# A change to a kernel

A Trainium2 kernel in raw Bass for eight cores. Each change is traced through the code before it is run; then its result is given, and at the end why.

## The inputs

From the reference program:

~~~python
D_MODEL = 1024
BATCH = 8
SEQ = 4096
DEPTH = 2
DEC_BATCH = 8
DEC_SEQ = 64
PAST_LEN = 1024
Q_BLOCK = 128
FOX_HEADS = 8
FOX_HEAD_DIM = 64
FOX_DIM = FOX_HEADS * FOX_HEAD_DIM
CONV_DIM = 512
CONV_WIDTH = 3
GMLP_CHUNK = 128
GMLP_GROUPS = 8
GMLP_DIM = D_MODEL
GMLP_GROUP_DIM = GMLP_DIM // GMLP_GROUPS
MEM_LEN = 256
MEM_HEADS = 4
MEM_HEAD_DIM = 128
MEM_DIM = MEM_HEADS * MEM_HEAD_DIM
D_FF = ((8 * D_MODEL + 3 * 256 - 1) // (3 * 256)) * 256
N_EVEN = (DEPTH + 1) // 2
N_ODD = DEPTH // 2
DEEPNORM_ALPHA = (2 * DEPTH) ** 0.25
DEEPNORM_BETA = (8 * DEPTH) ** -0.25
LN_EPS = 1e-5
EVEN_SPLITS = (FOX_DIM, 2 * FOX_DIM, 3 * FOX_DIM, 3 * FOX_DIM + FOX_HEADS,
               3 * FOX_DIM + FOX_HEADS + CONV_DIM, 3 * FOX_DIM + FOX_HEADS + 2 * CONV_DIM)
EVEN_IN_DIM = 3 * FOX_DIM + FOX_HEADS + 3 * CONV_DIM
def setup_inputs(seed: int = 0) -> dict:
    key = jax.random.key(seed)
    ks = iter(jax.random.split(key, 40))
    nrm = lambda shape, s=1.0: jax.random.normal(next(ks), shape, jnp.float32) * s
    d = D_MODEL
    return {
        'x_prompt': nrm((BATCH, SEQ, d)),
        'x_sample': nrm((DEC_BATCH, DEC_SEQ, d)),
        'cache_fox_k': nrm((N_EVEN, DEC_BATCH, PAST_LEN, FOX_HEADS, FOX_HEAD_DIM)),
        'cache_fox_v': nrm((N_EVEN, DEC_BATCH, PAST_LEN, FOX_HEADS, FOX_HEAD_DIM)),
        'cache_fox_logf': jax.nn.log_sigmoid(nrm((N_EVEN, DEC_BATCH, PAST_LEN, FOX_HEADS)) + 2.5),
        'state_conv': nrm((N_EVEN, DEC_BATCH, CONV_WIDTH - 1, CONV_DIM), 0.5),
        'cache_mem_k': nrm((DEPTH, DEC_BATCH, MEM_LEN, MEM_HEADS, MEM_HEAD_DIM)),
        'cache_mem_v': nrm((DEPTH, DEC_BATCH, MEM_LEN, MEM_HEADS, MEM_HEAD_DIM)),
        'mem_prompt': nrm((BATCH, MEM_LEN, d)),
        'w_in_even': nrm((N_EVEN, d, EVEN_IN_DIM), d ** -0.5),
        'b_forget': jax.random.uniform(next(ks), (N_EVEN, FOX_HEADS), jnp.float32, 1.0, 4.0),
        'conv_w': nrm((N_EVEN, CONV_WIDTH, CONV_DIM), CONV_WIDTH ** -0.5),
        'w_out_even': nrm((N_EVEN, FOX_DIM + CONV_DIM, d), (FOX_DIM + CONV_DIM) ** -0.5 * DEEPNORM_BETA),
        'w_in_odd': nrm((N_ODD, d, 2 * GMLP_DIM), d ** -0.5),
        'b_in_odd': nrm((N_ODD, 2 * GMLP_DIM), 0.02),
        'gmlp_norm_g': 1.0 + nrm((N_ODD, GMLP_DIM), 0.02),
        'gmlp_norm_b': nrm((N_ODD, GMLP_DIM), 0.02),
        'gmlp_w_s': nrm((N_ODD, GMLP_GROUPS, GMLP_CHUNK, GMLP_CHUNK), GMLP_CHUNK ** -0.5),
        'gmlp_b_s': 1.0 + nrm((N_ODD, GMLP_GROUPS, GMLP_CHUNK), 0.02),
        'w_out_odd': nrm((N_ODD, GMLP_DIM, d), GMLP_DIM ** -0.5 * DEEPNORM_BETA),
        'mem_w_q': nrm((DEPTH, d, MEM_DIM), d ** -0.5),
        'mem_w_k': nrm((DEPTH, d, MEM_DIM), d ** -0.5),
        'mem_w_v': nrm((DEPTH, d, MEM_DIM), d ** -0.5),
        'mem_w_o': nrm((DEPTH, MEM_DIM, d), MEM_DIM ** -0.5 * DEEPNORM_BETA),
        'ffn_w_gate': nrm((DEPTH, d, D_FF), d ** -0.5),
        'ffn_w_up': nrm((DEPTH, d, D_FF), d ** -0.5),
        'ffn_w_down': nrm((DEPTH, D_FF, d), D_FF ** -0.5 * DEEPNORM_BETA),
        'ln_g': 1.0 + nrm((DEPTH, 3, d), 0.02),
        'ln_b': nrm((DEPTH, 3, d), 0.02),
    }
~~~

## The kernel

This version passes the check below. Parts that the changes do not touch are left out, as marked.

~~~python
import contextlib
from dataclasses import dataclass
import numpy as np
import concourse.bass as bass
import concourse.mybir as mybir
from concourse.bass_utils import run_bass_kernel_spmd
F32 = mybir.dt.float32
BF16 = mybir.dt.bfloat16
AF = mybir.ActivationFunctionType
ALU = mybir.AluOpType
NTILE = 8
SMP = 8
ALPHA = float((2 * 2) ** 0.25)
EPS = 1e-5
MSC = float(128 ** -0.5)
TOK = 4160
WSPEC = {
    'win0': (1024, 3080), 'wout0': (1024, 1024), 'win1': (1024, 2048), 'wout1': (1024, 1024),
}
for _l in range(2):
    WSPEC[f'mq{_l}'] = (1024, 512); WSPEC[f'mk{_l}'] = (1024, 512); WSPEC[f'mv{_l}'] = (1024, 512)
    WSPEC[f'mo{_l}'] = (512, 1024)
    WSPEC[f'fg{_l}'] = (1024, 2816); WSPEC[f'fu{_l}'] = (1024, 2816); WSPEC[f'fd{_l}'] = (2816, 1024)
BIG = 210944
class Counts:
    def __init__(self, known):
        self.known = known
        self.at = {}
        self.n = {}
        self.bank = {}
    def mark(self, sem, key, by):
        self.n[sem] = self.n.get(sem, 0) + by
        self.at[sem, key] = self.n[sem]
        return by
class Lane:
    def __init__(self, e, name, sems, counts):
        self.e = e
        self.name = name
        self.sems = sems
        self.counts = counts
        self.seen = {}
    def wait_ge(self, sem, key):
        if not self.counts.known:
            return
        v = self.counts.known[sem, key]
        if v > self.seen.get(sem, 0):
            self.seen[sem] = v
            self.e.wait_ge(self.sems[sem], v)
    def done(self, key):
        return self.sems[self.name], self.counts.mark(self.name, key, 1)
    def landed(self, sem, key):
        return self.sems[sem], self.counts.mark(sem, key, 16)
# ... lines 53 to 62 left out
ORDER = [0, SMP, 1, 2, 3, 4, 5, 6, 7]
GORDER = [0, 1, 2, 3, 4, 5, 6, 7, SMP]
TAG = {t: GORDER.index(t) for t in GORDER}
def cols_of(t):
    return (4096, 64) if t == SMP else (t * 512, 512)
FFN_TILES = [(i * 384, 384) for i in range(10)] + [(3840, 320)]
XSEQ = [(t, s) for t in ORDER for s in range(1 if t == SMP else 4)]
XIDX = {k: i for i, k in enumerate(XSEQ)}
XSLOT = {k: i % 2 for i, k in enumerate(XSEQ)}
STGSEQ = [(p, t, s) for t in ORDER for p in ('kt', 'vt') for s in range(1 if t == SMP else 4)]
STGIDX = {k: i for i, k in enumerate(STGSEQ)}
PIECES = [(4096, 64, SMP)] + [(t * 512 + j * 256, 256, t) for t in range(NTILE) for j in range(2)]
# ... lines 75 to 98 left out
        for k, (stage, at) in enumerate(piece_stages(u)):
            places.setdefault(max(18 if u < 3 else 0, int(begin[u] + at * turn)), []).append((begin[u] + at * turn, u, k, stage))
    for u, (_, _, t) in enumerate(PIECES[1:15], 1):
        at = max(begin[u] - 0.5 * turn, 8 * (t + 1) * (t + 2) + 4)
# ... lines 103 to 125 left out
STEPS, ATT, ATT_TAIL = attention_order()
# ... lines 127 to 129 left out
    def norm_of(i):
        at = {3: [('st', i)], 4: [('sub', i, 0)], 5: [('rs', i), ('sub', i, 1)], 6: [('mul', i, 0)], 7: [('mul', i, 1)]}
        for c in range(8):
            at.setdefault(7 + c, []).append(('aff', i, c))
        if l == 0:
            at[15] = [('sp', i)]
        else:
            for s in range(3):
                at[16 + 2 * s] = [('y', i, s)]
        return at
    for i in range(n):
        out.append(('ld', i))
        at = norm_of(i - 1) if i > 0 else {}
# ... lines 143 to 150 left out
def gmlp_order():
    out = []
    last = len(GORDER)
# ... lines 154 to 210 left out
    return out + [('free', 2)], end + [('aff', q, 1, c) for c in range(8)] + [('sp', q)]
def spread(main, fill, first):
    out = list(main[:first])
    rest = main[first:]
    done = 0
    for k, x in enumerate(rest):
        out.append(x)
        upto = (k + 1) * len(fill) // len(rest)
        for stages in fill[done:upto]:
            out += stages if isinstance(stages, list) else [stages]
        done = upto
    return out
# ... lines 223 to 229 left out
    two = lambda stages: [stages[j:j + 2] for j in range(0, len(stages), 2)]
# ... lines 231 to 236 left out
    at = first.index(('g', ('v', 0, 3)))
# ... lines 238 to 247 left out
PLAN = whole_order()
def build_once(known):
    nc = bass.Bass("TRN2", target_bir_lowering=False)
    din = lambda name, shape: nc.dram_tensor(name, list(shape), F32, kind="ExternalInput").ap()
    dout = lambda name, shape: nc.dram_tensor(name, list(shape), F32, kind="ExternalOutput").ap()
# ... lines 253 to 267 left out
    hid = lambda name, shape, dt: nc.dram_tensor(name, list(shape), dt, kind="Internal").ap()
    XD = [hid(f'x_{k}', (128, 8, TOK), F32) for k in range(4)]
    QD = hid('q_d', (128, 4, 4096), BF16); CVD = hid('cv_d', (128, 4, 4096), BF16); ATD = hid('at_d', (128, 4, 4096), BF16)
    MKD = hid('mk_d', (128, 4, 256), BF16); MVD = hid('mv_d', (128, 2, 512), BF16)
    counts = Counts(known)
    es = contextlib.ExitStack()
    with es:
        sb = lambda name, shape, dt: es.enter_context(nc.sbuf_tensor(name, list(shape), dt))
        ident = sb('ident', (128, 128), F32); ident_b = sb('ident_b', (128, 128), BF16)
        colsA = sb('colsA', (128, 96), F32); colsB = sb('colsB', (128, 44), F32)
        inv_b = sb('inv_b', (128, 128), BF16); ones_b = sb('ones_b', (128, 128), BF16)
        big = sb('big', (128, BIG // 2), BF16)
        PS = [es.enter_context(nc.psum_tensor(f'ps{i}', [128, 512], F32)) for i in range(8)]
        def view(off, shape, dt):
            n = int(np.prod(shape))
            a = big[:, off // 2: off // 2 + n] if dt == BF16 else big[:, off // 2: off // 2 + 2 * n].bitcast(F32)
            if len(shape) == 2:
                return a.rearrange("p (a b) -> p a b", a=shape[0])
            if len(shape) == 3:
                return a.rearrange("p (a b c) -> p a b c", a=shape[0], b=shape[1])
            return a
        KT = view(0, (4, 4096), BF16)
# ... lines 290 to 297 left out
        ca = [view(164352 + i * 2048, (512,), F32) for i in range(2)]
        QTst = view(168448, (4, 512), BF16); CVst = view(172544, (4, 512), BF16)
        kcs = view(176640, (8, 512), BF16)
        stg = [view(184832 + i * 2048, (512,), F32) for i in range(4)]
        sS = [view(193024 + i * 2304, (9, 64), F32) for i in range(2)]
        sP = [view(197632 + i * 1152, (9, 64), BF16) for i in range(2)]
        sR = view(199936, (64,), F32)
        tri = view(201216, (128,), F32); onesf = view(201728, (128,), F32)
        lf = view(202240, (32, 8), F32)
        biasb = [view(201216 + i * 1024, (32, 8), F32) for i in range(2)]
        ctok = view(203264, (32, 8), F32); carry = view(204288, (33, 8), F32)
        mask_b = view(205376, (128,), BF16); eight = view(205632, (128,), BF16)
        bfb = view(205888, (8,), F32); lft = view(205952, (4, 8), F32)
        ctok_s = view(206080, (9, 8), F32); carry_s = view(206400, (10, 8), F32); lf_s = view(206720, (9, 8), F32)
        bias_s = view(207040, (9, 8), F32)
        hist = view(207360, (4, 2), F32); hist_s = view(207424, (4, 2), F32)
        T2f = view(207488, (3, 8), F32)
        FR = [view(209152 + i * 64, (4, 4), F32) for i in range(2)]
        catS = view(207616, (8, 64), BF16); QS = view(208640, (4, 64), BF16)
        wout0 = view(65792, (8, 1024), BF16); mq0 = view(82176, (8, 512), BF16); mo0 = view(90368, (4, 1024), BF16)
        mkv = [view(98560 + i * 8192, (8, 512), BF16) for i in range(2)]
        norm1 = Norm((None, view(184704, (2, 256), F32)), view(186752, (512,), F32), view(188800, (512,), F32),
                     view(190848, (512,), BF16), view(191872, (512,), BF16), view(119808, (256,), F32), view(120832, (256,), F32),
                     view(121856, (256,), F32))
        catL = [view(98560 + i * 4096, (8, 256), BF16) for i in range(2)]
# ... lines 323 to 326 left out
        catA = [view(147456 + i * 4096, (4, 512), BF16) for i in range(2)]
        Pb = [view(156032 + i * 2048, (2, 512), BF16) for i in range(4)]
        aug = view(164224, (4, 384), BF16)
        QT = view(167296, (4, 512), BF16)
        QM = view(171392, (4, 256), BF16); OM = view(173440, (4, 256), BF16)
        PM = [view(175488 + i * 1024, (2, 256), BF16) for i in range(2)]
# ... lines 333 to 338 left out
        HT = view(139264, (22, 384), BF16)
# ... lines 340 to 354 left out
        UT = view(108544, (8, 512), BF16); VN = view(116736, (4, 1024), BF16); GT = view(124928, (8, 512), BF16)
# ... lines 356 to 378 left out
        wide = lambda a, k, n: a[:, 0:n].unsqueeze(1).to_broadcast([128, k, n])
        asb = lambda p: p.bitcast(BF16)
        two = lambda p, n: p[:, 0:2 * n].rearrange("p (a b) -> p a b", a=2)
# ... lines 382 to 393 left out
        sems = {n: es.enter_context(nc.semaphore('s_' + n)) for n in names}
        block = es.enter_context(nc.Block())
        def tensor_program(pe):
# ... lines 397 to 399 left out
            def claim(b, key, *by):
                for who, k in freed.get(b, ()):
                    pe.wait_ge(who, k)
                freed[b] = by
                counts.bank[key] = b
                return PS[b]
            def rotate(banks, key, *by):
                i = turn.get(banks, 0)
                turn[banks] = i + 1
                return claim(banks[i % len(banks)], key, *by)
            def chain(out, ks, lhs, rhs, first, last):
                for kc in ks:
                    i = mm(out, lhsT=lhs(kc), rhs=rhs(kc), start=(kc == first), stop=(kc == last))
                return i
            def moments(ln, n, N, banks):
                pe.wait_ge('pool', ('sum', ln))
                b6 = rotate(banks, ('mean', ln), ('dve', ('mu', ln)))
                b7 = rotate(banks, ('msq', ln), ('dve', ('var', ln)))
                mm(b6[:, 0:n], lhsT=inv_b[:, :], rhs=N.sbf[:, 0:n], start=True, stop=True)
                mm(b7[:, 0:n], lhsT=inv_b[:, :], rhs=N.qbf[:, 0:n], start=True, stop=True).then_inc(*pe.done(('st', ln)))
            ALL = tuple(range(8))
            def xpose(i, subs):
                t = ORDER[i]
                sw = 64 if t == SMP else 128
                for s in subs:
                    slot = XSLOT[t, s]
                    pe.wait_ge(f'xi{slot}', ('x', t, s))
                    for half in range(2):
                        ps = rotate(ALL, ('xin', t, s, half), ('act', ('xin', t, s, half)))
                        for q in range(4):
                            c = half * 4 + q
                            last = tr(out=ps[:, q * 128:q * 128 + sw], in_=xin[slot][0:sw, c * 128:(c + 1) * 128], identity=ident[0:sw, 0:sw])
                        last.then_inc(*pe.done(('xin', t, s, half)))
# ... lines 433 to 441 left out
            for i, t in enumerate(ORDER):
# ... lines 443 to 471 left out
                for cc in range(4):
# ... lines 473 to 477 left out
                    if cc == 0:
                        ps = rotate(ALL, ('cum', t), ('dve', ('cum', t)))
                        pe.wait_ge('dve', ('lf', t))
                        if t == SMP:
# ... lines 482 to 484 left out
                            mm(ps[0:64, 128:136], lhsT=tri[0:64, 0:64], rhs=lf_s[0:64, 8, :], start=True, stop=True)
                            mm(ps[:, 136:144], lhsT=onesf[0:64, :], rhs=lf_s[0:64, 8, :], start=True, stop=True).then_inc(*pe.done(('cum', t)))
                        else:
                            mm(ps[:, 0:32], lhsT=tri[:, :], rhs=lf[:, 4 * t:4 * t + 4, :], start=True, stop=True)
                            mm(ps[:, 32:64], lhsT=onesf[:, :], rhs=lf[:, 4 * t:4 * t + 4, :], start=True, stop=True).then_inc(*pe.done(('cum', t)))
                if t == SMP:
                    pe.wait_ge('c_kst', 0)
# ... lines 492 to 496 left out
                    for h in range(9):
                        if h < 8:
# ... lines 499 to 504 left out
                            for b in range(8):
                                mm(pa[:, b * 64:(b + 1) * 64], lhsT=KT[p0:p0 + 64, c, (23 + b) * 128:(24 + b) * 128], rhs=QS[p0:p0 + 64, c, :], start=True, stop=True)
                            mm(pb[0:64, 0:64], lhsT=KT[p0:p0 + 64, c, 3968:4032], rhs=QS[p0:p0 + 64, c, :], start=True, stop=True).then_inc(*pe.done(('ss', h)))
                        if h > 0:
                            c, e_ = (h - 1) // 2, (h - 1) % 2
                            po = rotate(ALL, ('so', h - 1), ('dve', ('scat', h - 1)))
                            pe.wait_ge('c_vc', 0)
# ... lines 512 to 514 left out
                            for b in range(9):
                                kw = 64 if b == 8 else 128
                                p = sP[(h - 1) % 2][0:kw, b, :]
                                mm(po[64 * e_:64 * e_ + 64, 0:64], lhsT=Vs[0:kw, 23 + b, (h - 1) * 64:h * 64], rhs=p, start=(b == 0), stop=(b == 8))
                            for b in range(9):
                                kw = 64 if b == 8 else 128
                                p = sP[(h - 1) % 2][0:kw, b, :]
                                last = mm(po[64 * e_:64 * e_ + 64, 64:128], lhsT=ones_b[0:kw, 0:64], rhs=p, start=(b == 0), stop=(b == 8))
                            last.then_inc(*pe.done(('so', h - 1)))
            SB = ((0, 1), (2, 3))
            FILL = (6, 7)
            hold = {}
            TAIL = (6, 7, 0, 1, 2, 3)
            def fill_bank(u, part, key, *by):
                return rotate(TAIL, key, *by) if u >= 15 else claim(6 + part, key, *by)
            def attention(it):
                kind = it[0]
                if kind == 'S':
                    g = it[1]
                    t, c, b = STEPS[g]
                    qlo = max(0, b - 4 * t) * 128
                    pair = [claim(SB[g % 2][e_], ('s', g, e_), ('act', ('exp', g, e_))) for e_ in range(2)]
                    pe.wait_ge(f'qt{c}', t)
                    for e_ in range(2):
                        p0 = e_ * 64
                        last = mm(pair[e_][:, qlo:512], lhsT=KT[p0:p0 + 64, c, b * 128:(b + 1) * 128], rhs=QT[p0:p0 + 64, c, qlo:512], start=True, stop=(b < 4 * t or qlo >= 384))
                    if b >= 4 * t and qlo < 384:
                        pe.wait_ge('dve', ('aug', t, c))
                        for e_ in range(2):
                            p0 = e_ * 64
                            last = mm(pair[e_][:, qlo:384], lhsT=eight[p0:p0 + 64, :], rhs=aug[p0:p0 + 64, c, qlo:384], start=False, stop=True)
                    last.then_inc(*pe.done(('s', g)))
                elif kind == 'PV':
                    g = it[1]
                    t, c, b = STEPS[g]
                    d = b - 4 * t
                    qlo = max(0, d) * 128
                    pe.wait_ge(*(('dve', ('mask', g)) if d >= 0 else ('act', ('exp', g, 1))))
                    first, end = b in (0, 4 * t), b in (4 * t - 1, 4 * t + 3)
                    part = 'past' if d < 0 else 'now'
                    if first:
                        claim(4, ('o', t, c), ('dve', ('evac', t, c, part)))
                    for e_ in range(2):
                        mm(PS[4][64 * e_:64 * e_ + 64, qlo:512], lhsT=Vs[:, b, c * 128 + 64 * e_:c * 128 + 64 * e_ + 64], rhs=Pb[g % 4][:, e_, qlo:512], start=first, stop=end)
                    if first:
                        claim(5, ('den', t, c), ('dve', ('rec', t, c, part)))
                    for e_ in range(2):
                        last = mm(PS[5][64 * e_:64 * e_ + 64, qlo:512], lhsT=ones_b[:, 0:64], rhs=Pb[g % 4][:, e_, qlo:512], start=first, stop=end)
                    last.then_inc(*pe.done(('pv', g)))
                elif kind == 'wo':
# ... lines 565 to 600 left out
                elif kind == 'sm':
                    _, u, h = it
                    _, n, t = PIECES[u]
                    K = memKTs0 if t == SMP else memKT0
# ... lines 605 to 610 left out
                elif kind == 'om':
                    _, u, h = it
                    _, n, t = PIECES[u]
                    V = memVs0 if t == SMP else memV0
# ... lines 615 to 715 left out
            def gated(it):
# ... lines 717 to 768 left out
                elif kind == 'sm':
                    h = it[2]
                    K = memKTs1 if t == SMP else memKT1
                    pe.wait_ge('act', ('qm1', t, h))
                    pe.wait_ge(*(('act', ('kms', 1)) if t == SMP else ('mk1', 0)))
                    for mb in range(2):
                        ps = rotate(six, ('sm1', t, h, mb), ('act', ('pm1', t, h, mb)))
                        mm(ps[:, 0:n], lhsT=K[:, h, mb * 128:(mb + 1) * 128], rhs=QMg(t)[:, h, 0:n], start=True, stop=True).then_inc(*pe.done(('sm1', t, h, mb)))
                elif kind == 'om':
                    h = it[2]
                    V = memVs1 if t == SMP else memV1
# ... lines 780 to 805 left out
        def scalar_program(act):
            bank = lambda key: PS[counts.bank[key]]
            run = act.e.activation
            def stage(key, n_rows):
                i = STGIDX[key]
                act.wait_ge('pe', key)
                if key[0] == 'vt':
                    act.wait_ge('dve', key)
                if i >= 4:
                    act.wait_ge(f'so{i % 4}', STGSEQ[i - 4])
                act.e.copy(out=stg[i % 4][0:n_rows, :], in_=bank(key)[0:n_rows, :]).then_inc(*act.done(key))
            def square(ln, m, n, x, N, prior):
                act.wait_ge('dve', ('res', ln, m))
                if m >= 2:
                    act.wait_ge('pool', ('qa', ln, max(1, m - 2)))
                elif prior is not None:
                    act.wait_ge('pool', ('sum', prior))
                run(out=N.sq[m % 2][:, 0:n], in_=x[:, m, 0:n], func=AF.Square).then_inc(*act.done(('sq', ln, m)))
            def deviation(ln, n, N):
                act.wait_ge('dve', ('var', ln))
                run(out=N.rstd[:, 0:n], in_=N.var[:, 0:n], func=AF.Ln, bias=EPS).then_inc(*act.done(('lnv', ln)))
                act.wait_ge('act', ('lnv', ln))
                run(out=N.rstd[:, 0:n], in_=N.rstd[:, 0:n], func=AF.Exp, scale=-0.5).then_inc(*act.done(('rstd', ln)))
            def affine(ln, n, x, l, k, c):
                act.wait_ge('dve', ('nrm', ln, c // 4))
                run(out=x[:, c, 0:n], in_=x[:, c, 0:n], func=AF.Identity, bias=lnb(l, k, c), scale=lng(l, k, c)).then_inc(*act.done(('aff', ln, c)))
            def evict_x(i, subs):
                t = ORDER[i]
                sw = 64 if t == SMP else 128
                for s in subs:
                    for half in range(2):
                        act.wait_ge('pe', ('xin', t, s, half))
                        if i > 0:
                            act.wait_ge('x0s', ORDER[i - 1])
                            act.wait_ge('dve', ('xb', ORDER[i - 1], 0 if ORDER[i - 1] == SMP else 3))
                        act.e.copy(out=xTa[:, half * 4:half * 4 + 4, s * 128:s * 128 + sw],
                                   in_=four(bank(('xin', t, s, half))[:, :])[:, :, 0:sw]).then_inc(*act.done(('xin', t, s, half)))
# ... lines 843 to 848 left out
            for i, t in enumerate(ORDER):
# ... lines 850 to 862 left out
                for c in range(4):
                    act.wait_ge('pe', ('k', t, c))
                    act.e.copy(out=KT[:, c, k0:k0 + n], in_=bank(('k', t, c))[:, 0:n]).then_inc(*act.done(('k', t, c)))
                evict_x(i + 1, nxt[0:2]) if nxt else None
                for p in ('kt', 'vt'):
# ... lines 868 to 902 left out
            def mem_out(key):
                j = outs[0]
                outs[0] += 1
                if j >= 4:
                    act.wait_ge(f'mo{j % 4}', j - 4)
                act.e.copy(out=mst_out[j % 4][:, :], in_=bank(key)[:, :]).then_inc(*act.done(key))
            def attention(it):
# ... lines 910 to 913 left out
                elif kind == 'S':
# ... lines 915 to 921 left out
                    for e_ in range(2):
                        h = 2 * c + e_
                        run(out=Pb[g % 4][:, e_, qlo:512], in_=bank(('s', g, e_))[:, qlo:512], func=AF.Exp, bias=biasb[t % 2][:, b, h:h + 1],
                            scale=0.125).then_inc(*act.done(('exp', g, e_)))
                elif kind == 'rc':
                    _, t, c = it
# ... lines 928 to 960 left out
                elif kind == 'mem':
                    _, part, l = it
                    if part == 'k':
                        K = memKT0 if l == 0 else memX[0]
# ... lines 965 to 1002 left out
            def prepare(k):
                if k == 0:
                    act.wait_ge('pe', ('kms', 1))
                    act.e.copy(out=memKTs1[:, :, :], in_=asb(bank(('kms', 1))[:, :]).rearrange("p (c x) -> p c x", c=4)).then_inc(*act.done(('kms', 1)))
                    return
                for j in range(2):
                    act.wait_ge('pe', ('wsT', j))
                    act.e.copy(out=wsT[:, 4 * j:4 * j + 4, :], in_=four(bank(('wsT', j))[:, :])).then_inc(*act.done(('wsT', j)))
            prior = [None]
            def recip(t, h, n):
                r = Rg(t, h)[:, 0:n]
                act.wait_ge('pe', ('om1', t, h))
                if h >= 2:
                    act.wait_ge('dve', ('om1', t, h - 2))
                run(out=r, in_=bank(('dm1', t, h))[:, 0:n], func=AF.Ln).then_inc(*act.done(('dml', t, h)))
                act.wait_ge('act', ('dml', t, h))
                run(out=r, in_=r, func=AF.Exp, scale=-1.0).then_inc(*act.done(('rcm', t, h)))
# ... lines 1020 to 1086 left out
        def vector_program(dve):
# ... lines 1088 to 1090 left out
            def residual(ln, m, n, x):
                dve.wait_ge('pe', ('proj', ln, m))
                stt(out=x[:, m, 0:n], in0=x[:, m, 0:n], scalar=ALPHA, in1=bank(('proj', ln, m))[:, 0:n],
                    op0=ALU.mult, op1=ALU.add).then_inc(*dve.done(('res', ln, m)))
            def moments(ln, n, N):
                dve.wait_ge('pe', ('st', ln))
                copy(out=N.mu[:, 0:n], in_=bank(('mean', ln))[:, 0:n]).then_inc(*dve.done(('mu', ln)))
                dve.wait_ge('dve', ('mu', ln))
                tt(out=N.var[:, 0:n], in0=N.mu[:, 0:n], in1=N.mu[:, 0:n], op=ALU.mult).then_inc(*dve.done(('mm', ln)))
                dve.wait_ge('dve', ('mm', ln))
                tt(out=N.var[:, 0:n], in0=bank(('msq', ln))[:, 0:n], in1=N.var[:, 0:n], op=ALU.subtract).then_inc(*dve.done(('var', ln)))
            def center(ln, n, x, N, h):
                v = x[:, 4 * h:4 * h + 4, 0:n]
                tt(out=v, in0=v, in1=wide(N.mu, 4, n), op=ALU.subtract).then_inc(*dve.done(('sub', ln, h)))
            def scale_up(ln, n, x, N, h):
                v = x[:, 4 * h:4 * h + 4, 0:n]
                dve.wait_ge('act', ('rstd', ln))
                dve.wait_ge('dve', ('sub', ln, h))
                tt(out=v, in0=v, in1=wide(N.rstd, 4, n), op=ALU.mult).then_inc(*dve.done(('nrm', ln, h)))
            def normalize(ln, n, x, N):
                for h in range(2):
                    v = x[:, 4 * h:4 * h + 4, 0:n]
                    tt(out=v, in0=v, in1=wide(N.mu, 4, n), op=ALU.subtract).then_inc(*dve.done(('sub', ln, h)))
                dve.wait_ge('act', ('rstd', ln))
                for h in range(2):
                    v = x[:, 4 * h:4 * h + 4, 0:n]
                    dve.wait_ge('dve', ('sub', ln, h))
                    tt(out=v, in0=v, in1=wide(N.rstd, 4, n), op=ALU.mult).then_inc(*dve.done(('nrm', ln, h)))
            def cast_x(i, subs):
                t = ORDER[i]
                sw = 64 if t == SMP else 128
                for s in subs:
                    dve.wait_ge('act', ('xin', t, s, 1))
                    copy(out=xba[i % 2][:, :, s * 128:s * 128 + sw], in_=xTa[:, :, s * 128:s * 128 + sw]).then_inc(*dve.done(('xb', t, s)))
            cast_x(0, (0, 1, 2, 3))
            for i, t in enumerate(ORDER):
# ... lines 1127 to 1138 left out
                dve.wait_ge('pe', ('f', t))
                dve.wait_ge('bfb', 0)
                tt(out=lt, in0=bank(('f', t))[0:sw, 0:8 * nsub].rearrange("p (a b) -> p a b", a=nsub), in1=bfb[0:sw, :].unsqueeze(1).to_broadcast([sw, nsub, 8]),
                   op=ALU.add).then_inc(*dve.done(('f', t)))
# ... lines 1143 to 1147 left out
                for cc in range(4):
# ... lines 1149 to 1168 left out
                    if cc == 0:
                        dve.wait_ge('pe', ('cum', t))
                        ps = bank(('cum', t))
                        if t == SMP:
# ... lines 1173 to 1180 left out
                            dve.wait_ge('dve', ('cum', t))
                            tt(out=bias_s[:, 0:8, :], in0=wide(carry_s[:, 9, :], 8, 8), in1=ctok_s[:, 0:8, :], op=ALU.subtract)
                            tt(out=bias_s[0:64, 8, :], in0=carry_s[0:64, 9, :], in1=ctok_s[0:64, 8, :], op=ALU.subtract).then_inc(*dve.done('bias_s'))
                        else:
# ... lines 1185 to 1191 left out
                if t == SMP:
                    dve.wait_ge('dve', 'bias_s')
                    for h in range(9):
                        if h < 8:
# ... lines 1196 to 1203 left out
                            dve.wait_ge('act', ('sexp', h))
                            tt(out=sP[k][0:64, 8, :], in0=sP[k][0:64, 8, :], in1=mask_b[0:64, 0:64], op=ALU.mult).then_inc(*dve.done(('smask', h)))
                        if h > 0:
                            g = h - 1
                            c, e_ = g // 2, g % 2
                            lo = 64 * e_
                            ps = bank(('so', g))
                            r = sR[lo:lo + 64, :]
                            dve.wait_ge('pe', ('so', g))
                            if g > 0:
                                dve.wait_ge('dve', ('scat', g - 1))
                            dve.e.reciprocal(out=r, in_=ps[lo:lo + 64, 64:128]).then_inc(*dve.done(('srec', g)))
                            dve.wait_ge('dve', ('srec', g))
                            tt(out=catS[lo:lo + 64, c, :], in0=ps[lo:lo + 64, 0:64], in1=r, op=ALU.mult).then_inc(*dve.done(('scat', g)))
            for j in range(4):
                dve.wait_ge(f'so{j}', [k for k in STGSEQ if STGIDX[k] % 4 == j][-1])
            dve.wait_ge('cvd', 7)
            def mask(g):
                t, c, b = STEPS[g]
                if b >= 4 * t:
                    q0 = (b - 4 * t) * 128
                    p = Pb[g % 4][:, :, q0:q0 + 128]
                    dve.wait_ge('act', ('exp', g, 1))
                    tt(out=p, in0=p, in1=wide(mask_b, 2, 128), op=ALU.mult).then_inc(*dve.done(('mask', g)))
            last_s = {}
            for g, (t, c, b) in enumerate(STEPS):
                last_s[t, c] = g
            def attention(it):
                kind = it[0]
                if kind == 'bias':
                    t = it[1]
                    nb = 4 * t + 4
                    if t >= 2:
                        dve.wait_ge('act', ('exp', last_s[t - 2, 3], 1))
                    if t == 1:
                        dve.wait_ge('lfs', 7)
                    if t > 0:
                        dve.wait_ge('dve', ('frd', t - 1)) if t > 1 else None
                        tt(out=biasb[t % 2][:, 0:nb - 4, :], in0=wide(carry[:, nb - 4, :], nb - 4, 8), in1=ctok[:, 0:nb - 4, :], op=ALU.subtract)
                        for e_ in range(2):
                            half = carry[64 * e_:64 * e_ + 64, :, :].rearrange("p i (c e) -> p i c e", e=2)[:, :, :, e_]
                            last = tt(out=FR[t % 2][64 * e_:64 * e_ + 64, :, :], in0=half[:, nb - 3:nb + 1, :],
                                      in1=half[:, nb - 4, :].unsqueeze(1).to_broadcast([64, 4, 4]), op=ALU.subtract)
                        last.then_inc(*dve.done(('frd', t)))
                    tt(out=biasb[t % 2][:, nb - 4:nb, :], in0=wide(carry[:, nb, :], 4, 8), in1=ctok[:, nb - 4:nb, :], op=ALU.subtract).then_inc(*dve.done(('bias', t)))
                    if t > 0:
                        dve.wait_ge('dve', ('aug', t - 1, 3))
                    tt(out=T2f[:, :, :], in0=carry[:, nb - 3:nb, :], in1=wide(carry[:, nb, :], 3, 8), op=ALU.subtract).then_inc(*dve.done(('t2', t)))
                elif kind == 'aug':
                    _, t, c = it
                    dve.wait_ge('pool', 'augz')
                    dve.wait_ge('dve', ('t2', t))
                    if t > 0:
                        dve.wait_ge('pe', ('s', last_s[t - 1, c]))
                    for e_ in range(2):
                        last = copy(out=aug[64 * e_:64 * e_ + 1, c, :].rearrange("p (i j) -> p i j", i=3),
                                    in_=T2f[64 * e_:64 * e_ + 1, :, 2 * c + e_:2 * c + e_ + 1].to_broadcast([1, 3, 128]))
                    last.then_inc(*dve.done(('aug', t, c)))
                elif kind == 'S':
                    if it[1] > 0:
                        mask(it[1] - 1)
                elif kind == 'PV':
                    g = it[1]
                    t, c, b = STEPS[g]
                    if g == len(STEPS) - 2:
                        mask(g + 1)
                    if b in (4 * t - 1, 4 * t + 3):
                        dve.wait_ge('pe', ('pv', g))
                    if b == 4 * t - 1:
                        dve.wait_ge('act', ('fr', t))
                        dve.wait_ge('dve', ('cat', t, c - 1) if c > 0 else ('cat', t - 1, 3))
                        f = FR[t % 2][:, :, c].unsqueeze(2).to_broadcast([128, 4, 128])
                        tt(out=four(Nu[:, :]), in0=four(bank(('o', t, c))[:, :]), in1=f, op=ALU.mult).then_inc(*dve.done(('evac', t, c, 'past')))
                        tt(out=four(De[:, :]), in0=four(bank(('den', t, c))[:, :]), in1=f, op=ALU.mult).then_inc(*dve.done(('rec', t, c, 'past')))
                    elif b == 4 * t + 3:
                        if (t, c) != (0, 0):
                            dve.wait_ge('dve', ('cat', t, c - 1) if c > 0 else ('cat', t - 1, 3))
                        if t == 0:
# ... lines 1282 to 1343 left out
                elif kind == 'mem' and it[1] == 'v':
                    l = it[2]
                    V = memV0 if l == 0 else memX[1]
# ... lines 1347 to 1373 left out
            def prepare(k):
                if k == 0:
                    return
                dve.wait_ge('bs2', 0)
                for g in range(8):
                    dve.wait_ge('pe', ('rows', g // 4))
                    stt(out=BS2[:, g, :], in0=bank(('rows', g // 4))[:, (g % 4) * 128:(g % 4 + 1) * 128], scalar=gnbcol(g), in1=BS2[:, g, :],
                        op0=ALU.mult, op1=ALU.add).then_inc(*dve.done(('bs2', g)))
            def v_moments(t, s, sw):
                for half in range(2):
                    dve.wait_ge('act', ('vg', t, s))
                    last = dve.e.bn_stats(out=bns[0:sw, s, half, :], in_=vst[s][0:sw, half * 512:(half + 1) * 512])
                last.then_inc(*dve.done(('bn', t, s)))
                dve.wait_ge('dve', ('bn', t, s))
                dve.e.bn_aggr(out=mvar[0:sw, s, :], in_=bns[0:sw, s, :, :]).then_inc(*dve.done(('vm', t, s)))
# ... lines 1389 to 1464 left out
        def pool_program(pool):
            e = pool.e
            tt = e.tensor_tensor
            def wload(i, key, dst, src):
                e.dma_start(out=dst, in_=src).then_inc(*pool.landed(f'wt{i}', key))
            W = {n: W32[n].rearrange("(kc p) m -> p kc m", p=128) for n in WSPEC}
            def add_up(ln, m, n, x, N, own, prior):
# ... lines 1472 to 1488 left out
                   op=ALU.add).then_inc(*pool.done(('sa', ln, m)))
                if m > 1:
                    pool.wait_ge('pool', ('qa', ln, m - 1))
                if own:
                    pool.wait_ge('pool', ('sq', ln, m))
                else:
                    pool.wait_ge('act', ('sq', ln, m))
                q0 = N.sq[0] if (m == 1 and not own) else N.qacc
                tt(out=(N.qbf if m == 7 else N.qacc)[:, 0:n], in0=q0[:, 0:n], in1=sq[:, 0:n], op=ALU.add).then_inc(*pool.done(('sum', ln) if m == 7 else ('qa', ln, m)))
            e.memset(onesf[:], 1.0)
            e.memset(ones_b[:], 1.0)
            e.memset(eight[:], 0.0).then_inc(*pool.done('ones'))
            pool.wait_ge('pool', 'ones')
            e.affine_select(out=ident[:], in_=onesf[:], pattern=[[-1, 128]], compare_op=ALU.is_equal, fill=0.0, base=0, channel_multiplier=1).then_inc(*pool.done('ident'))
            e.affine_select(out=tri[:], in_=onesf[:], pattern=[[1, 128]], compare_op=ALU.is_ge, fill=0.0, base=0, channel_multiplier=-1)
            e.affine_select(out=mask_b[:], in_=ones_b[:], pattern=[[1, 128]], compare_op=ALU.is_ge, fill=0.0, base=0, channel_multiplier=-1).then_inc(*pool.done('sel'))
            pool.wait_ge('pool', 'sel')
            e.memset(eight[0:1, :], 8.0).then_inc(*pool.done('eight0'))
            pool.wait_ge('pool', 'eight0')
            e.memset(eight[64:65, :], 8.0).then_inc(*pool.done('eight'))
            pool.wait_ge('pool', 'eight')
            e.memset(inv_b[:], 1.0 / 1024)
            e.memset(carry[:, 0, :], 0.0)
            e.memset(carry_s[:, 0, :], 0.0)
            e.memset(hist[:, :, :], 0.0)
            pool.wait_ge('pool', 'ident')
            e.tensor_copy(out=ident_b[:], in_=ident[:]).then_inc(*pool.done('masks'))
            for blk, (w0, w) in enumerate([(j * 256, 256) for j in range(6)] + [(1536, 8)] +
                                          [(w0 + 256 * half, 256) for half in range(2) for w0 in (1544, 2568, 2056)]):
# ... lines 1518 to 1520 left out
            pool.wait_ge('dve', ('bg', 7, 3))
            e.memset(aug[:, :, :], 0.0).then_inc(*pool.done('augz'))
            pool.wait_ge('pe', ('bg', 7, 3))
            e.dma_start(out=mst, in_=memp.rearrange("(a p) d -> p a d", p=128)).then_inc(*pool.landed('mst', 0))
# ... lines 1525 to 1534 left out
            def attention(it):
# ... lines 1536 to 1540 left out
                elif kind in ('wo', 'mo') and it[3] == (3 if kind == 'wo' else 1):
# ... lines 1542 to 1554 left out
                    elif prior[0] is not None:
                        pool.wait_ge('pool', ('sum', prior[0]))
                    tt(out=(qacc if m == 0 else sq), in0=pair(m), in1=pair(m), op=ALU.mult).then_inc(*pool.done(('sq', ln, m)))
                    if m > 0:
                        if m == 3 and prior[0] is not None:
                            pool.wait_ge('pe', ('st', prior[0]))
                        if m > 1:
                            pool.wait_ge('pool', ('sa', ln, m - 1))
                        tt(out=sout, in0=(pair(0) if m == 1 else sacc), in1=pair(m), op=ALU.add).then_inc(*pool.done(('sa', ln, m)))
                        pool.wait_ge('pool', ('sq', ln, m))
                        tt(out=qout, in0=qacc, in1=sq, op=ALU.add).then_inc(*pool.done(('sum', ln) if m == 3 else ('qa', ln, m)))
# ... lines 1566 to 1578 left out
                elif kind == 'free':
                    pool.wait_ge('pe', ('pv', len(STEPS) - 1))
                    ffn_weights(pool, 0, 'g', range(1))
                    ffn_weights(pool, 0, 'u', range(1))
# ... lines 1583 to 1611 left out
            def prepare(k):
                if k == 0:
                    return
                for g in range(8):
                    pool.wait_ge('gws', 0)
                    e.affine_select(out=gst[g], in_=gst[g], pattern=[[-1, 128]], compare_op=ALU.is_ge, fill=0.0, base=0, channel_multiplier=1).then_inc(*pool.done('tril'))
            sums = []
            def gated(it):
# ... lines 1620 to 1664 left out
        def ffn_weights(pool, l, part, blocks):
            src = {'g': f'fg{l}', 'u': f'fu{l}', 'd': f'fd{l}'}[part]
            dst, s0 = {'g': (fg, 0), 'u': (fu, 11), 'd': (fd, 22)}[part]
            w = W32[src].rearrange("(kc p) m -> p kc m", p=128)
            for j in blocks:
                pool.e.dma_start(out=dst[:, fdslot(l, j) if part == 'd' else j, :, :], in_=w[:, :, j * 256:(j + 1) * 256]).then_inc(*pool.landed(f'wt{s0 + j}', ('ffn', l, part, j)))
        def ffn_x(pool, l, i):
            c0, n = FFN_TILES[i]
            if i >= 2:
                pool.wait_ge('pe', ('u', l, i - 2, 21))
            pool.e.dma_start(out=xbf[i % 2][:, :, 0:n], in_=XD[1 if l == 0 else 3][:, :, c0:c0 + n]).then_inc(*pool.landed(f'xb{i % 2}', ('ffn', l, i)))
        def gmlp_x(pool, t):
            c0, n = cols_of(t)
            i = TAG[t]
            if i >= 2:
                pool.wait_ge('pe', ('u', GORDER[i - 2], 7))
            need = min(10, (c0 + n - 1) // 384)
            for j in (need, need - 1):
                if j >= 0:
                    pool.wait_ge(f'xs{j % 2}', ('x2', j))
            pool.e.dma_start(out=xbg[i % 2][:, :, 0:n], in_=XD[2][:, :, c0:c0 + n]).then_inc(*pool.landed(f'xb{i % 2}', ('gmlp', t)))
        def gmlp_weights(pool, f):
            W = {n: W32[n].rearrange("(kc p) m -> p kc m", p=128) for n in ('win1', 'wout1', 'mq1', 'mo1')}
# ... lines 1688 to 1702 left out
        def sync_program(sp):
            dma = sp.e.dma_start
            loaded = [0]
            def load_to(k):
                while loaded[0] <= min(k, len(XSEQ) - 1):
                    j = loaded[0]
                    loaded[0] += 1
                    t, s = XSEQ[j]
                    tok0, n = cols_of(t)
                    sw = 64 if t == SMP else 128
                    if j >= 2:
                        sp.wait_ge('pe', ('xin',) + XSEQ[j - 2] + (1,))
                    src = xs if t == SMP else xp[tok0 + s * 128:tok0 + s * 128 + sw, :]
                    dma(out=xin[j % 2][0:sw, :], in_=src).then_inc(*sp.landed(f'xi{j % 2}', ('x', t, s)))
            def spill_x0(i):
                t = ORDER[i]
                tok0, n = cols_of(t)
                sp.wait_ge('act', ('xin', t, 0 if t == SMP else 3, 1))
                dma(out=XD[0][:, :, tok0:tok0 + n], in_=xTa[:, :, 0:n]).then_inc(*sp.landed('x0s', t))
# ... lines 1722 to 1728 left out
            load_to(3)
            dma(out=bfb, in_=b_forget[0:1, :].partition_broadcast(128)).then_inc(*sp.landed('bfb', 0))
            dma(out=lf_s[:, 0:8, :], in_=cfl.rearrange("(a p) d -> p a d", p=128)).then_inc(*sp.landed('c_lf', 0))
            for cc in range(4):
                dma(out=hist_s[:, cc, :], in_=sconv[:, cc * 128:(cc + 1) * 128].rearrange("j p -> p j"), allow_slow_non_contiguous=True).then_inc(*sp.landed('c_hist', cc))
            load_to(5)
            spill_x0(0)
            for i, t in enumerate(ORDER):
# ... lines 1737 to 1762 left out
                if t in (SMP, 7):
                    for cc in range(4):
                        dma(out=(css if t == SMP else csp)[:, cc * 128:(cc + 1) * 128].rearrange("j p -> p j"), in_=(hist_s if t == SMP else hist)[:, cc, :],
                            allow_slow_non_contiguous=True).then_inc(*sp.landed('css', (t, cc)))
            last_s = {}
            for g, (t, c, b) in enumerate(STEPS):
# ... lines 1769 to 1774 left out
            def attention(it):
                kind = it[0]
                if kind == 'qt':
                    _, t, c = it
                    if t > 0:
                        sp.wait_ge('pe', ('s', last_s[t - 1, c]))
                    dma(out=QT[:, c, :], in_=QD[:, c, t * 512:(t + 1) * 512]).then_inc(*sp.landed(f'qt{c}', t))
                elif kind == 'cs':
                    t = it[1]
# ... lines 1784 to 1908 left out
        def _(e):
            tensor_program(Lane(e, 'pe', sems, counts))
        @block.scalar
        def _(e):
            scalar_program(Lane(e, 'act', sems, counts))
        @block.vector
        def _(e):
            vector_program(Lane(e, 'dve', sems, counts))
        @block.gpsimd
        def _(e):
            pool_program(Lane(e, 'pool', sems, counts))
        @block.sync
        def _(e):
            sync_program(Lane(e, 'sp', sems, counts))
    return nc, counts
def build_program():
    _, counted = build_once({})
    return build_once(counted.at)[0]
# ... lines 1927 to 1955 left out
_CACHE = {}
def kernel(**inputs):
# ... lines 1958 to 1963 left out
    R = res.results
# ... lines 1965 to 1981 left out
~~~

## The check

Each version is built for the chip and then run in the instruction-level simulator with its race detector on. The run must end, and the outputs must be finite and agree with the reference within bounds. A version can fail by a data race, a semaphore race, a deadlock, NaN or inf, wrong values, a read of memory that it has not written, or a refusal by the build. The simulator fills memory that was never written with NaN and refuses most reads of bytes that still belong to an earlier tile.

## Change 1, to the kernel above

~~~diff
--- before.py
+++ after.py
@@ -307,7 +307,7 @@
         biasb = [view(201216 + i * 1024, (32, 8), F32) for i in range(2)]
         ctok = view(203264, (32, 8), F32); carry = view(204288, (33, 8), F32)
         mask_b = view(205376, (128,), BF16); eight = view(205632, (128,), BF16)
-        bfb = view(205888, (8,), F32); lft = view(205952, (4, 8), F32)
+        neg_b = view(210432, (128,), BF16); bfb = view(205888, (8,), F32); lft = view(205952, (4, 8), F32)
         ctok_s = view(206080, (9, 8), F32); carry_s = view(206400, (10, 8), F32); lf_s = view(206720, (9, 8), F32)
         bias_s = view(207040, (9, 8), F32)
         hist = view(207360, (4, 2), F32); hist_s = view(207424, (4, 2), F32)
@@ -537,19 +537,22 @@
                     pe.wait_ge(f'qt{c}', t)
                     for e_ in range(2):
                         p0 = e_ * 64
-                        last = mm(pair[e_][:, qlo:512], lhsT=KT[p0:p0 + 64, c, b * 128:(b + 1) * 128], rhs=QT[p0:p0 + 64, c, qlo:512], start=True, stop=(b < 4 * t or qlo >= 384))
+                        last = mm(pair[e_][:, qlo:512], lhsT=KT[p0:p0 + 64, c, b * 128:(b + 1) * 128], rhs=QT[p0:p0 + 64, c, qlo:512], start=True, stop=(b < 4 * t))
                     if b >= 4 * t and qlo < 384:
                         pe.wait_ge('dve', ('aug', t, c))
                         for e_ in range(2):
                             p0 = e_ * 64
-                            last = mm(pair[e_][:, qlo:384], lhsT=eight[p0:p0 + 64, :], rhs=aug[p0:p0 + 64, c, qlo:384], start=False, stop=True)
+                            last = mm(pair[e_][:, qlo:384], lhsT=eight[p0:p0 + 64, :], rhs=aug[p0:p0 + 64, c, qlo:384], start=False, stop=False)
+                    if b >= 4 * t:
+                        for e_ in range(2):
+                            last = mm(pair[e_][:, qlo:qlo + 128], lhsT=ident_b[:, :], rhs=neg_b[:, :], start=False, stop=True)
                     last.then_inc(*pe.done(('s', g)))
                 elif kind == 'PV':
                     g = it[1]
                     t, c, b = STEPS[g]
                     d = b - 4 * t
                     qlo = max(0, d) * 128
-                    pe.wait_ge(*(('dve', ('mask', g)) if d >= 0 else ('act', ('exp', g, 1))))
+                    pe.wait_ge('act', ('exp', g, 1))
                     first, end = b in (0, 4 * t), b in (4 * t - 1, 4 * t + 3)
                     part = 'past' if d < 0 else 'now'
                     if first:
@@ -1218,13 +1221,6 @@
             for j in range(4):
                 dve.wait_ge(f'so{j}', [k for k in STGSEQ if STGIDX[k] % 4 == j][-1])
             dve.wait_ge('cvd', 7)
-            def mask(g):
-                t, c, b = STEPS[g]
-                if b >= 4 * t:
-                    q0 = (b - 4 * t) * 128
-                    p = Pb[g % 4][:, :, q0:q0 + 128]
-                    dve.wait_ge('act', ('exp', g, 1))
-                    tt(out=p, in0=p, in1=wide(mask_b, 2, 128), op=ALU.mult).then_inc(*dve.done(('mask', g)))
             last_s = {}
             for g, (t, c, b) in enumerate(STEPS):
                 last_s[t, c] = g
@@ -1259,14 +1255,9 @@
                         last = copy(out=aug[64 * e_:64 * e_ + 1, c, :].rearrange("p (i j) -> p i j", i=3),
                                     in_=T2f[64 * e_:64 * e_ + 1, :, 2 * c + e_:2 * c + e_ + 1].to_broadcast([1, 3, 128]))
                     last.then_inc(*dve.done(('aug', t, c)))
-                elif kind == 'S':
-                    if it[1] > 0:
-                        mask(it[1] - 1)
                 elif kind == 'PV':
                     g = it[1]
                     t, c, b = STEPS[g]
-                    if g == len(STEPS) - 2:
-                        mask(g + 1)
                     if b in (4 * t - 1, 4 * t + 3):
                         dve.wait_ge('pe', ('pv', g))
                     if b == 4 * t - 1:
@@ -1498,9 +1489,11 @@
             e.memset(onesf[:], 1.0)
             e.memset(ones_b[:], 1.0)
             e.memset(eight[:], 0.0).then_inc(*pool.done('ones'))
+            zero_b = eight[:]
             pool.wait_ge('pool', 'ones')
             e.affine_select(out=ident[:], in_=onesf[:], pattern=[[-1, 128]], compare_op=ALU.is_equal, fill=0.0, base=0, channel_multiplier=1).then_inc(*pool.done('ident'))
             e.affine_select(out=tri[:], in_=onesf[:], pattern=[[1, 128]], compare_op=ALU.is_ge, fill=0.0, base=0, channel_multiplier=-1)
+            e.affine_select(out=neg_b[:], in_=zero_b, pattern=[[1, 128]], compare_op=ALU.is_ge, fill=-30000.0, base=0, channel_multiplier=-1)
             e.affine_select(out=mask_b[:], in_=ones_b[:], pattern=[[1, 128]], compare_op=ALU.is_ge, fill=0.0, base=0, channel_multiplier=-1).then_inc(*pool.done('sel'))
             pool.wait_ge('pool', 'sel')
             e.memset(eight[0:1, :], 8.0).then_inc(*pool.done('eight0'))
~~~

### Trace

1. The diff, hunk by hunk.
 a. `neg_b = view(210432, (128,), BF16)`: 256 new bytes of `big`.
 b. PE 'S': score `stop` is now `b < 4 * t`; aug `stop=False`; a new ident_b × neg_b matmul on `[qlo:qlo+128]` of both banks.
 c. PE 'PV': waits on `('exp', g, 1)` for every g.
 d. DVE: `mask` deleted.
 e. DVE: both calls of `mask` deleted.
 f. Pool: `zero_b = eight[:]` and an `affine_select` into neg_b.

2. Does neg_b fit and collide? Bytes 210432 to 210688, below BIG = 210944. Printed neighbours: catS 207616–208640, QS 208640–209152, FR 209152–209280. biasb ends at 203264, eight at 205888, hist_s at 207456, T2f at 207584. No printed view reaches 210432. The view lines 290–297, 323–326, 333–338, 340–354 and 356–378 are left out, so a tile at the top of `big` cannot be excluded from print. What is shown gives no overlap.

3. Is neg_b written properly? The pool program does `e.memset(eight[:], 0.0).then_inc(*pool.done('ones'))`, then `pool.wait_ge('pool', 'ones')`, then the select. So `zero_b` is zero in all 128 partitions when read, and both operands are [128,128] bf16 in SBUF, legal for GpSimd. With pattern step 1 and multiplier -1 the tested value is j - p. For p=0 all j keep 0. For p=64, j=0..63 get -30000 and j=64..127 keep 0. For p=127 only j=127 keeps 0. This is the same test as mask_b, with key as partition and query as column: 0 where mask_b held 1, and -30000 where it held 0.

4. Can `e.memset(eight[0:1, :], 8.0)` overtake the select's read of eight? It is behind `pool.wait_ge('pool', 'sel')`, and 'sel' is posted by the mask_b select, issued after the neg_b select. The Trainium skill's GPSIMD page says consecutive Pool instructions are no barrier between cores, but each core starts N+1 only after its share of N, and completion needs all eight cores. So completion of the mask_b select implies completion of the neg_b select. The memset therefore follows the read.

5. Does PE see neg_b written? The first S step using it has t=0, b=0, qlo=0. It enters `if b >= 4 * t and qlo < 384` and executes `pe.wait_ge('dve', ('aug', t, c))`. The DVE aug step waits on `('pool', 'augz')`, posted after 'masks', which is later than the select on the pool queue. ident_b is written by the 'masks' instruction itself, so both operands are covered. For d=3 (qlo=384) the aug wait is skipped. If the steps of one (t,c) run in ascending b, an earlier diagonal step has already waited. attention_order is partly left out, but any earlier diagonal step with d<3 suffices, and PE issues in order. The kernel's earlier cumulative sums also passed through pool-made tri, though those PE waits are not all printed.

6. Are the PSUM flags sound?
 - t=0, d=0: score clears the bank and writes 0:512; aug adds into 0:384; neg adds into 0:128.
 - d=2: score 256:512, aug 256:384, neg 256:384.
 - d=3: score 384:512 with stop False, then neg 384:512 with stop True. Before the change this case had stop True on the score.
 - Past block (b<4t): score with stop True, neither extra.
 Every neg column was written by the score matmul with start=True just before, so its bit is set and it accumulates. No matmul with stop True writes the columns outside the last matmul (d=0, 128:512). By the skill's PSUM page `last_mm` has no observable effect; in the older version columns 384:512 of a d<3 step were also read with no stop over them. The flags change no sum.

7. Does a 128-row matmul after a 64-row one into the same bank collide? Score e_=1 uses rows 64–127 and neg uses rows 0–127. The PSUM page's hazard is two different row tiles of one tiling mode at once; a full-array matmul shares the row groups of the earlier one, and matmuls start and complete in program order. The sample loop likewise accumulates `Vs[0:kw]` with kw=128 and then kw=64 into one bank. No conflict follows. Output is 128 fp32 columns, within one bank, and operands are both bf16 with K=128 and M=128.

8. Are values right? ident.T @ neg_b = neg_b; -30000 rounds in bf16 to about -29952. Forbidden entries give exp(0.125·(s − 29952) + bias), near exp(−3744), which is 0. Allowed entries add exact 0, so Pb holds what mask multiplication gave. No 0·inf appears, since -30000 is finite. The denominator matmul reads the same Pb.

9. Which wait replaces the mask wait? ACT runs exp e_=0 then e_=1 on a strict FIFO, so `('exp', g, 1)` covers both halves of Pb[g % 4]. exp itself needs the scores complete: `last.then_inc(*pe.done(('s', g)))` now hangs on the neg matmul of e_=1, the last one issued, so exp cannot read too early and PE is out of both banks. ACT's lines 915–921, with the Pb reuse wait, are left out.

10. What did DVE lose? Each mask carried `dve.wait_ge('act', ('exp', g, 1))`. Does any later DVE write lean on it? biasb for t>=2 waits on `('exp', last_s[t - 2, 3], 1)` itself. aug waits on `('s', last_s[t - 1, c])`, posted after the aug matmul. T2f waits on the last aug; the past evacuation waits on `('pv', g)`, `('fr', t)` and 'cat'. Lane.seen skips a wait only when an actual wait reached that value, so a formerly skipped wait now gets emitted. Lines 1282–1343 are left out.

11. Does a key `('mask', g)` survive somewhere? The printed PV wait was its only reader; the sample's 'smask' is another key and still uses mask_b. With both `S` calls gone, kind 'S' falls through the printed branches. No cycle arises: PE has fewer waits, and the neg matmul adds none.

12. Weighing: no printed line yields a fault. The riskiest new access is the PE read of neg_b, ordered by aug → augz → the pool queue. The residual doubt is an unseen view over bytes 210432–210688, or an unseen wait that leaned on the mask. The forecast is a pass.

Verdict before the run: it passes the check (chance of passing: 77 in 100).

### Result

The version passed the check. It also gave the right result on a Trainium2 chip.

## Why change 1 passed

A near version failed with a data race:

~~~text
PsumBankConflict: PSUM bank conflict (core 0): PE WRITE(ps0) and the earlier PE WRITE(ps0) both use PSUM bank 0, partitions 0-31, and nothing orders them: the earlier instruction is PE instruction #2771 and engine PE is only synchronized with PE instructions through #2766. PSUM collision: two Tensor Engine matmuls from different row tiles (stationary operands at SBUF partitions 0 and 64, tiling mode 64x128) write the same PSUM bank quadrant (partitions 0-127 and 0-127) without ordering. The PE array runs different row tiles of one tiling mode concurrently; on trn2 this is NRT error 1004 (PSUM_COLLISION) at 4 or more fp32 columns per matmul and silently wrong sums at 1-2 columns.
[cut]
~~~

From that version to this one:

~~~diff
--- before.py
+++ after.py
@@ -545,8 +545,6 @@
                             last = mm(pair[e_][:, qlo:384], lhsT=eight[p0:p0 + 64, :], rhs=aug[p0:p0 + 64, c, qlo:384], start=False, stop=False)
                     if b >= 4 * t:
-                        for half in range(2):
-                            for e_ in range(2):
-                                p0 = 64 * ((e_ + half) % 2)
-                                last = mm(pair[e_][:, qlo:qlo + 128], lhsT=ident_b[p0:p0 + 64, :], rhs=neg_b[p0:p0 + 64, :], start=False, stop=(half == 1))
+                        for e_ in range(2):
+                            last = mm(pair[e_][:, qlo:qlo + 128], lhsT=ident_b[:, :], rhs=neg_b[:, :], start=False, stop=True)
                     last.then_inc(*pe.done(('s', g)))
                 elif kind == 'PV':
~~~

The most fragile place is the new matmul's row tile. A score matmul reads `KT[p0:p0 + 64, ...]` with `p0 = e_ * 64` and writes `pair[e_]`; the aug matmul does the same with `eight[p0:p0 + 64, :]`. So each bank's score and aug writes come from one 64-row tile.

The near version broke that pairing with `p0 = 64 * ((e_ + half) % 2)`. For e_ = 0 it wrote `pair[0]` from partitions 0 at half 0 and from 64 at half 1. The message reports that case: ps0, "stationary operands at SBUF partitions 0 and 64, tiling mode 64x128". Among the diagonal step's writes to `pair[0]`, only the half-1 matmul starts at partition 64. The score, aug and half-0 matmuls before it start at partition 0, and the message does not say which of them is #2771.

The rule is in the message and the Trainium skill's PSUM page: different row tiles of one tiling mode must not write one bank quadrant unordered. Issue order between the two did not satisfy the checker.

Here `lhsT=ident_b[:, :], rhs=neg_b[:, :]` uses all 128 rows, so no second 64-row tile enters the bank. The simulator passed it, and a Trainium2 chip separately gave the right result. `last` is then the final matmul of e_ = 1, and it posts `('s', g)` for the exps.

The trace in hindsight. The forecast was right. Step 7 decided it: it asked about row tiles and separated a full-array matmul from "two different row tiles of one tiling mode". Step 12 ranked the read of `neg_b` as riskiest instead, although the near version failed at the matter of step 7.

Step 11 is false in "With both `S` calls gone": one `mask` call stood under 'S' (`mask(it[1] - 1)`), the other under 'PV' (`mask(g + 1)`). Its "PE has fewer waits" is not what the diff shows either: the wait under 'PV' is replaced, not removed, by one on the exp that the mask itself waited for.

Step 2 rested on left-out view lines, step 5 partly on the unseen step order, and steps 9 and 10 on left-out waits. The pass shows that none of these doubts made this version fail the check.

To carry over. When a matmul is added to a bank that 64-row matmuls already write, compare the start partition and row count of its stationary operand with theirs.
